# A change to a kernel

A Trainium2 kernel in Tile. Each change is traced through the code before it is run; then its result is given, and at the end why.

## The inputs

From the reference program:

~~~python
D_MODEL = 2048
BATCH = 1
SEQ = 256
DEPTH = 2
DEC_BATCH = 8
DEC_SEQ = 1
PAST_LEN = 2048
PAGE_SIZE = 128
N_MIXERS = 2
N_CONV_LAYERS = (DEPTH + 1) // N_MIXERS
N_HGRN_LAYERS = DEPTH // N_MIXERS
D_CONV = D_MODEL
CONV_WIDTH = 31
HGRN_EXPAND = 128
HGRN_HEADS = D_MODEL // HGRN_EXPAND
HGRN_DK = HGRN_EXPAND
HGRN_DV = D_MODEL // HGRN_HEADS
CHUNK = 64
D_FF = 5632
FFN_WIDTH = 3
EPS = 1e-6
kernel_name = "hybrid_conformer_hgrn2_convffn_step"
_drawn_inputs = setup_inputs
def setup_inputs(seed: int = 0) -> dict:
    key = jax.random.key(seed)
    ks = jax.random.split(key, 32)
    def nrm(k, shape, scale):
        return jax.random.normal(k, shape, dtype=jnp.float32) * scale
    D = D_MODEL
    return {
        'x_prompt': nrm(ks[0], (BATCH, SEQ, D), 1.0),
        'x_sample': nrm(ks[1], (DEC_BATCH, DEC_SEQ, D), 1.0),
        'state_conv': nrm(ks[2], (N_CONV_LAYERS, DEC_BATCH, CONV_WIDTH - 1, D_CONV), 0.5),
        'state_hgrn': nrm(ks[3], (N_HGRN_LAYERS, DEC_BATCH, HGRN_HEADS, HGRN_DK, HGRN_DV), 0.3),
        'state_ffn': nrm(ks[4], (DEPTH, DEC_BATCH, FFN_WIDTH - 1, 2 * D_FF), 1.0),
        'norm_mix': 1.0 + nrm(ks[5], (DEPTH, D), 0.02),
        'norm_ffn': 1.0 + nrm(ks[6], (DEPTH, D), 0.02),
        'norm_final': 1.0 + nrm(ks[7], (D,), 0.02),
        'conv_w_pw1': nrm(ks[8], (N_CONV_LAYERS, D, 2 * D_CONV), D ** -0.5),
        'conv_b_pw1': nrm(ks[9], (N_CONV_LAYERS, 2 * D_CONV), 0.02),
        'conv_w_dw': nrm(ks[10], (N_CONV_LAYERS, CONV_WIDTH, D_CONV), CONV_WIDTH ** -0.5),
        'conv_b_dw': nrm(ks[11], (N_CONV_LAYERS, D_CONV), 0.02),
        'conv_ln_g': 1.0 + nrm(ks[12], (N_CONV_LAYERS, D_CONV), 0.02),
        'conv_ln_b': nrm(ks[13], (N_CONV_LAYERS, D_CONV), 0.02),
        'conv_w_pw2': nrm(ks[14], (N_CONV_LAYERS, D_CONV, D), D_CONV ** -0.5),
        'conv_b_pw2': nrm(ks[15], (N_CONV_LAYERS, D), 0.02),
        'hgrn_w_q': nrm(ks[16], (N_HGRN_LAYERS, D, HGRN_HEADS * HGRN_DK), D ** -0.5),
        'hgrn_w_f': nrm(ks[17], (N_HGRN_LAYERS, D, HGRN_HEADS * HGRN_DK), D ** -0.5),
        'hgrn_w_i': nrm(ks[18], (N_HGRN_LAYERS, D, HGRN_HEADS * HGRN_DV), D ** -0.5),
        'hgrn_w_g': nrm(ks[19], (N_HGRN_LAYERS, D, D), D ** -0.5),
        'hgrn_w_o': nrm(ks[20], (N_HGRN_LAYERS, D, D), D ** -0.5),
        'hgrn_lb_raw': nrm(ks[21], (N_HGRN_LAYERS, HGRN_HEADS * HGRN_DK), 1.0),
        'hgrn_norm_g': 1.0 + nrm(ks[22], (N_HGRN_LAYERS, D), 0.02),
        'ffn_w_up': nrm(ks[23], (DEPTH, D, 2 * D_FF), D ** -0.5),
        'ffn_w_dw': nrm(ks[24], (DEPTH, FFN_WIDTH, 2 * D_FF), FFN_WIDTH ** -0.5),
        'ffn_b_dw': nrm(ks[25], (DEPTH, 2 * D_FF), 0.02),
        'ffn_w_down': nrm(ks[26], (DEPTH, D_FF, D), D_FF ** -0.5),
    }
def setup_inputs(seed=0):
    import zlib
    import numpy as np
    out = dict(_drawn_inputs(seed))
    spreads = {}
    factors = {'norm_final': 7.904,
     'conv_ln_g': 3.535,
     'conv_ln_b': 3.67,
     'hgrn_norm_g': 22.235,
     'ffn_b_dw': 2.981,
     'norm_ffn': 2.761,
     'conv_b_pw2': 4.614}
    for name, (base, spread) in spreads.items():
        noise = np.random.default_rng([zlib.crc32(name.encode()), seed]).standard_normal(out[name].shape)
        drawn = base * np.exp(spread * noise) if base else spread * noise
        out[name] = __import__('jax').numpy.asarray(drawn.astype(out[name].dtype))
    for name, factor in factors.items():
        out[name] = (out[name] * factor).astype(out[name].dtype)
    return out
~~~

## The kernel

This version passes the check below. Parts that the changes do not touch are left out, as marked.

~~~python
from contextlib import ExitStack
from itertools import zip_longest
import concourse.bass as bass
import concourse.tile as tile
from concourse import mybir
from concourse._compat import with_exitstack
F32 = mybir.dt.float32
F32R = mybir.dt.float32r
I32 = mybir.dt.int32
AF = mybir.ActivationFunctionType
ALU = mybir.AluOpType
AX = mybir.AxisListType
PSUM = bass.MemoryType.PSUM
DRAM = bass.MemoryType.DRAM
P = 128
D = 2048
KT = D // P
SEQ = 256
NB = 8
T = SEQ + NB
CW = 31
HEADS = 16
DFF = 5632
FT = DFF // P
CHUNKS = 4
FC = FT // CHUNKS
EPS = 1e-6
LV = [0, 1, 2, 4, 8, 16, 32]
_FIELDS = [
    ("norm_mix", 2 * KT), ("lb_raw", KT), ("b_pw1", 2 * KT), ("b_dw", KT), ("ln_g", KT), ("ln_b", KT), ("b_pw2", KT),
    ("norm_ffn", 2 * KT), ("norm_final", KT), ("hgrn_g", KT), ("w_dw", KT * CW),
    ("ffn_w", 2 * 2 * FT * 3), ("ffn_b", 2 * 2 * FT),
]
COL, NPAR = {}, 0
# ... lines 35 to 41 stand in the diff
TAPS, TAPS_LAST = (8, 17, CW), (7, 14, 18)
FAR_PE = TAPS_LAST[2]
B = 32
NL = len(LV) - 1
GATE_AFTER = (3, 4, 6, 7, 9, 10, 12, 13, 15)
HGRN, _g = [], 0
for _h in range(HEADS):
    HGRN += [("hf", _h), ("hq", _h), ("hi", _h)]
    if _h in GATE_AFTER:
        HGRN.append(("hg", _g))
        _g += 1
HGRN += [("hg", _h) for _h in range(_g, HEADS)]
@with_exitstack
def kernel_body(ctx: ExitStack, tc: tile.TileContext, a: dict):
    nc = tc.nc
    vec, act, pe, pool = nc.vector, nc.scalar, nc.tensor, nc.gpsimd
    ctx.enter_context(tc.manual_schedule(engines={mybir.EngineType.PE, mybir.EngineType.Activation, mybir.EngineType.DVE, mybir.EngineType.Pool}))
    cp = ctx.enter_context(tc.tile_pool(name="cp", bufs=1))
    sp = ctx.enter_context(tc.tile_pool(name="sp", bufs=1))
    wp = ctx.enter_context(tc.tile_pool(name="wp", bufs=3))
    ps = None
    def bank(name):
        return ps.tile([P, 512], F32, tag="pt", name=name)
    def stat_bank(name):
        return bank(name) if conv else ps.tile([P, 512], F32, tag="st", name=name, bufs=1)
    xall = cp.tile([P, KT, T], F32, tag="x", name="x")
    x = [xall[:, k, :] for k in range(KT)]
    par = cp.tile([P, NPAR], F32, tag="par", name="par")
    cst = cp.tile([P, P + len(LV) * 64], F32, tag="cst", name="cst")
    ones = cp.tile([P, P], F32, tag="ones", name="ones")
    vec.memset(ones, 1.0)
    near = COL["w_dw"]
    nc.sync.dma_start(par[:, :near], a["par"][:, :near])
    ident = cst[:, :P]
    def pcol(name, i):
        c = COL[name] + i
        return par[:, c : c + 1]
    order = []
    for i in range(KT):
        order += [("pw1", i), ("pw1", KT + i)]
    order += [("pw2", i) for i in range(KT)]
    def ffn_order(layer):
        ups = [[(f"up{layer}", j) for f in range(c * FC, c * FC + FC) for j in (f, FT + f)] for c in range(CHUNKS)]
        dns = [[(f"dn{layer}", c * KT + n) for n in range(KT)] for c in range(CHUNKS)]
        seq = ups[0]
        for c in range(1, CHUNKS):
            seq = seq + ups[c] + dns[c - 1]
        return seq + dns[-1]
    order += ffn_order(0)
    order += HGRN
    order += [("ho", i) for i in range(KT)]
    order += ffn_order(1)
    raw, parts = {}, {}
    cnt = dict(load=0, hi=0, lo=0, use=0)
    def depth(key):
        return FC if key[0].startswith("dn") else KT
    def load(between=None):
        if cnt["load"] < len(order):
            key = order[cnt["load"]]
            w = wp.tile([P, KT, P], F32, tag="w", name=f"w_{key[0]}_{key[1]}")
            src = a[key[0]][key[1]].rearrange("p (k m) -> p k m", m=P)
            if between is None:
                nc.sync.dma_start(w[:, : depth(key), :], src)
            else:
                for k in range(0, KT, 4):
                    between(k)
                    nc.sync.dma_start(w[:, k : k + 4, :], src[:, k : k + 4, :])
            raw[key] = w
            cnt["load"] += 1
    def split_hi():
        if cnt["hi"] < len(order):
            key = order[cnt["hi"]]
            cnt["hi"] += 1
            if key in NATIVE:
                parts[key] = (raw.pop(key), None)
# ... lines 117 to 119 left out
            act.copy(wh[:, :kk, :], raw[key][:, :kk, :])
            parts[key] = (wh, None)
    def split_lo():
        if cnt["lo"] < len(order):
# ... lines 124 to 130 left out
            vec.tensor_tensor(out=wl[:, :kk, :], in0=raw.pop(key)[:, :kk, :], in1=wh.bitcast(F32)[:, :kk, :], op=ALU.subtract)
# ... lines 132 to 136 left out
    def later(slots, fn, last=False, first=False):
        todo[slots][0 if first else 2 if last else 1].append(fn)
    def turn():
        todo.append(([], [], []))
# ... lines 141 to 146 left out
    def step(pt, ww, k, last, rhs, full):
        wh, wl = ww
        if wl is None:
            pe.matmul(pt[:, :T], wh[:, k, :], full[k], start=(k == 0), stop=last)
# ... lines 151 to 154 left out
        pe.matmul(pt[:, :T], wl[:, k, :], rh, start=False, stop=last)
    def slot(keys, rhs, full=None, ahead=AHEAD):
# ... lines 157 to 159 left out
        for key in keys:
            assert order[cnt["use"]] == key, (order[cnt["use"]], key)
            cnt["use"] += 1
            pts.append((bank(f"p_{key[0]}_{key[1]}"), parts.pop(key)))
# ... lines 164 to 177 left out
    def rsqrt_steps(y, v, t):
        yi = y.bitcast(I32)
        yield vec.tensor_scalar(out=yi, in0=v.bitcast(I32), scalar1=1, scalar2=None, op0=ALU.arith_shift_right)
        yield vec.tensor_scalar(out=yi, in0=yi, scalar1=-1.0, scalar2=float(0x5F3759DF), op0=ALU.mult, op1=ALU.add)
        for _ in range(3):
            yield vec.tensor_tensor(out=t, in0=v, in1=y, op=ALU.mult)
            yield vec.scalar_tensor_tensor(out=t, in0=t, scalar=-0.5, in1=y, op0=ALU.mult, op1=ALU.mult)
            yield vec.scalar_tensor_tensor(out=y, in0=t, scalar=1.5, in1=y, op0=ALU.add, op1=ALU.mult)
# ... lines 186 to 188 left out
    class Stats:
        def __init__(self, name, apart=False):
            self.name, self.n, self.apart = name, 0, apart
            self.y = sp.tile([P, T], F32, tag="rstd", name=f"rstd_{name}", bufs=2)
        def square(self, src):
            sq = sp.tile([P, T], F32, tag="sq", name=f"sq_{self.name}_{self.n}", bufs=3)
            act.activation(sq, src, AF.Square)
            return sq
        def add(self, sq):
            self.last = sq
            if self.n == KT - 1 and self.apart:
                return
            if self.n == 0:
                self.acc = sp.tile([P, T], F32, tag="acc", name=f"acc_{self.name}")
                self.first = sq
            else:
                vec.tensor_tensor(out=self.acc, in0=self.first if self.n == 1 else self.acc, in1=sq, op=ALU.add)
            self.n += 1
        def finish(self, pt=None):
            if pt is None:
                pt = stat_bank(f"st_{self.name}")
                pe.matmul(pt[:, :T], ones, self.acc, start=True, stop=True)
            v = sp.tile([P, T], F32, tag="nv", name=f"nv_{self.name}")
            t = sp.tile([P, T], F32, tag="nt", name=f"nt_{self.name}")
            vec.tensor_scalar(out=v, in0=pt[:, :T], scalar1=1.0 / D, scalar2=EPS, op0=ALU.mult, op1=ALU.add)
            rsqrt(self.y, v, t)
    def high(k, src, name, scale=None, h=None):
        if h is None:
            h = sp.tile([P, T], F32R, tag=f"h{k}", name=f"h_{name}_{k}")
        if scale is None:
            act.copy(h, src)
        else:
            act.activation(h, src, AF.Identity, scale=scale)
        return h
    def low(k, src, h, name, scale=None, lo=None):
        if lo is None:
            lo = sp.tile([P, T], F32R, tag=f"l{k}", name=f"l_{name}_{k}")
        if scale is None:
            vec.tensor_tensor(out=lo, in0=src, in1=h.bitcast(F32), op=ALU.subtract)
        else:
            vec.scalar_tensor_tensor(out=lo, in0=src, scalar=scale, in1=h.bitcast(F32), op0=ALU.mult, op1=ALU.subtract)
        return h, lo
    def residual(n, pt, st, hl, name, scale, bias=None):
        hold = {}
        def add():
            if bias is None:
                vec.tensor_tensor(out=x[n], in0=x[n], in1=pt[:, :T], op=ALU.add)
            else:
                vec.scalar_tensor_tensor(out=x[n], in0=pt[:, :T], scalar=bias, in1=x[n], op0=ALU.add, op1=ALU.add)
            if st is not None:
                hold["sq"] = st.square(x[n])
            if hl is not None:
                hl.append(high(n, x[n], name, scale(n)))
            elif st is not None:
                act.activation(x[n], x[n], AF.Identity, scale=pcol("norm_final", n))
        def rest():
            if hl is not None:
                hl[n] = low(n, x[n], hl[n], name, scale(n))
            if st is not None:
                st.add(hold["sq"])
        later(0, add)
        later(0, rest, last=True)
    lb = cp.tile([P, KT], F32, tag="lb", name="lb")
    lbc = cp.tile([P, KT], F32, tag="lbc", name="lbc")
    def lower_bounds():
        r = par[:, COL["lb_raw"] : COL["lb_raw"] + KT].unsqueeze(2)
        e = cp.tile([P, KT, 1], F32, tag="e", name="e")
        vec.tensor_reduce(out=lb, in_=r, axis=AX.X, op=ALU.max)
        vec.tensor_tensor(out=e, in0=r, in1=lb.unsqueeze(2), op=ALU.subtract)
        act.activation(e, e, AF.Exp)
        vec.tensor_reduce(out=lb, in_=e, axis=AX.X, op=ALU.add)
        vec.reciprocal(lb, lb)
        vec.tensor_tensor(out=e, in0=e, in1=lb.unsqueeze(2), op=ALU.mult)
        vec.tensor_tensor(out=lb, in0=e[:, :, 0], in1=e[:, :, 0], op=ALU.subtract)
# ... lines 263 to 269 stand in the diff
        load(lambda k: nc.sync.dma_start(xall[:, k : k + 4, :], a["x"][:, k : k + 4, :]))
        upto("load", load, 2)
        nc.sync.dma_start(par[:, near:], a["par"][:, near:])
        upto("load", load, 3)
        nc.sync.dma_start(cstate, a["cs"])
        st = Stats("mix0")
        xr = []
        for k in range(KT):
            sq = st.square(x[k])
            t = sp.tile([P, T], F32, tag=f"h{k}", name=f"xr{k}")
            vec.tensor_scalar(out=t, in0=x[k], scalar1=pcol("norm_mix", k), scalar2=None, op0=ALU.mult)
            st.add(sq)
            xr.append(t)
        csum = gp.tile([P, KT, NB], F32, tag="csum", name="csum")
        ulast = gp.tile([P, KT, CW - 1 + NB], F32, tag="ulast", name="ulast")
        wall = par[:, COL["w_dw"] : COL["w_dw"] + KT * CW].rearrange("p (k j) -> p k j", j=CW)
        def conv_state():
            vec.tensor_tensor(out=cstate, in0=cstate, in1=wall[:, :, : CW - 1].unsqueeze(3).to_broadcast((P, KT, CW - 1, NB)),
                              op=ALU.mult)
            n = CW - 1
            while n > 1:
                half = n // 2
                vec.tensor_tensor(out=cstate[:, :, :half, :], in0=cstate[:, :, :half, :],
                                  in1=cstate[:, :, half : 2 * half, :], op=ALU.add)
# ... lines 294 to 300 stand in the diff
            pool.memset(t[:, : CW - 1], 0.0)
        def square(i):
            sq = m["sq", i] = sp.tile([P, T], F32, tag="sq", name=f"sq_ln_{i}", bufs=3)
            act.activation(sq, c[i], AF.Square)
# ... lines 305 to 317 stand in the diff
                vec.tensor_tensor(out=sg, in0=pg[:, :T], in1=st.y, op=ALU.mult)
                pg = sg
            act.activation(sg, pg[:, :T], AF.Sigmoid, bias=pcol("b_pw1", KT + i))
        def glu(i, pa):
            sg = m.pop(("sg", i))
            u = us[i % 3][:, CW - 1 :]
            if i == 0:
                vec.tensor_tensor(out=u, in0=pa[:, :T], in1=st.y, op=ALU.mult)
                pa = u
            vec.scalar_tensor_tensor(out=u, in0=pa[:, :T], scalar=pcol("b_pw1", i), in1=sg, op0=ALU.add, op1=ALU.mult)
            m[i] = u
            act.copy(ulast[:, i, :], u[:, SEQ - CW + 1 :])
        def weight(i, d):
            return pcol("w_dw", i * CW + CW - 1 - d)
        def tap(i, dst, d, first):
            vec.scalar_tensor_tensor(out=dst[:, d - first : SEQ - first], in0=m[i][:, : SEQ - d], scalar=weight(i, d),
                                     in1=dst[:, d - first : SEQ - first], op0=ALU.mult, op1=ALU.add)
# ... lines 335 to 352 stand in the diff
                out = two
                if lo > top:
                    out = gp.tile([P, 2, SEQ - TAPS_LAST[1]], F32, tag="more", name=f"more{i}_{lo}", bufs=2)[:, :, : SEQ - top]
                for d in range(lo, hi):
                    act.activation(out[:, d - lo, :], padded[:, CW - 1 + top - d : CW - 1 + SEQ - d], AF.Identity, scale=weight(i, d))
                if lo > top:
                    pool.tensor_tensor(out=two[:, : hi - lo, :], in0=two[:, : hi - lo, :], in1=out[:, : hi - lo, :], op=ALU.add)
# ... lines 360 to 372 stand in the diff
            m["taps", i] = m["taps", i][n:]
# ... lines 374 to 395 stand in the diff
            for d in range(FAR_PE, CW):
                diag[d] = free[:, d - FAR_PE, :]
                act.activation(diag[d], ident, AF.Identity, scale=weight(KT - 1, d))
        def diagonal_taps():
            u = m[KT - 1]
# ... lines 401 to 425 stand in the diff
            for k in range(KT):
                g = gp.tile([P, T], F32, tag=f"xg{k}", name=f"xg{k}")
                vec.tensor_tensor(out=g, in0=xr[k], in1=st.y, op=ALU.mult)
                xg.append(g)
        xhl = []
        def high_parts():
            xhl.extend(high(k, xg[k], "xg") for k in range(KT))
        def low_parts():
            xhl[:] = [low(k, xg[k], xhl[k], "xg") for k in range(KT)]
        later(0, normalise, last=True)
        later(2, conv_state, last=True)
        later(2, high_parts, last=True)
        later(3, low_parts)
        for i in range(KT):
            first = i == 0
            if i == 1:
                nc.sync.dma_start(cst, a["cst"])
                nc.sync.dma_start(a["o_conv_old"], a["cs"][:, :, 1:, :])
            pa, = slot([("pw1", i)], xhl, xr if first else xg)
            pg, = slot([("pw1", KT + i)], xhl, xr if first else xg, ahead=AHEAD if i < KT - 1 else 0)
            later(0, lambda i=i, pg=pg: sigmoid(i, pg), first=True)
            later(0, lambda i=i, pa=pa: (glu(i, pa), begin_sums(i)), first=True)
            if 0 < i < KT - 1:
                later(0, lambda i=i: end_sums(i - 1))
            if i == KT - 1:
                later(0, diagonal_taps)
                later(0, lambda i=i: (products(i, CW), taps(i, CW), end_sums(i), square(i)), last=True)
                continue
            later(0, lambda i=i: products(i, 2), first=True)
# ... lines 455 to 475 stand in the diff
        p1 = bank("p_mu")
        p2 = bank("p_var")
        for pt, own, last in (p1, m["d"], c[-1]), (p2, m["q"], m["sq", KT - 1]):
            pe.matmul(pt[:, :T], ones, own, start=True, stop=False)
            pe.matmul(pt[:, :T], ones, last, start=False, stop=True)
        act.activation(tmp, p1[:, :T], AF.Square, scale=1.0 / D)
        act.mul(mu, p1[:, :T], 1.0 / D)
        vec.scalar_tensor_tensor(out=var, in0=p2[:, :T], scalar=1.0 / D, in1=tmp, op0=ALU.mult, op1=ALU.subtract)
        vec.tensor_scalar(out=var, in0=var, scalar1=EPS, scalar2=None, op0=ALU.add)
        upto("hi", split_hi, cnt["use"] + 3)
        halves = [tuple(z[:, lo : lo + T // 2] for z in (rl, var, tmp)) for lo in (0, T // 2)]
        for _ in zip(*[rsqrt_steps(*z) for z in halves]):
            pass
        hl = []
        lows = gp.tile([P, KT, T], F32R, tag="cstate", name="lows")
        for i in range(KT):
            vec.tensor_tensor(out=c[i], in0=c[i], in1=mu, op=ALU.subtract)
            vec.tensor_tensor(out=c[i], in0=c[i], in1=rl, op=ALU.mult)
            act.activation(c[i], c[i], AF.Silu, scale=pcol("ln_g", i), bias=pcol("ln_b", i))
            hl.append(high(i, c[i], "ln", h=gp.tile([P, T], F32R, tag=f"xg{i}", name=f"h_ln_{i}")))
            if i == KT // 2:
                upto("lo", split_lo, cnt["use"] + 3)
        def lowers():
            for i in range(KT):
                hl[i] = low(i, c[i], hl[i], "ln", lo=lows[:, i, :])
        later(0, lowers)
        st = Stats("ffn0")
        nxt = []
        for g in [[0, 1]] + [[n] for n in range(2, KT)]:
            pts = slot([("pw2", n) for n in g], hl, c)
            for n, pt in zip(g, pts):
                residual(n, pt, st, nxt, "ffn0", lambda k: pcol("norm_ffn", k), pcol("b_pw2", n))
        flush()
        hl = nxt
    ps = ctx.enter_context(tc.tile_pool(name="ps", bufs=6, space=PSUM))
    conv = False
    def conv_ffn(layer, hl, rs, scale):
        rstd = rs.y
        with ExitStack() as ph:
            fp = ph.enter_context(tc.tile_pool(name="fp", bufs=2))
            f1 = ph.enter_context(tc.tile_pool(name="f1", bufs=1))
            old = [f1.tile([P, 2 * FT, NB], F32, tag=f"old{r}", name=f"old{layer}_{r}") for r in range(2)]
            pre = f1.tile([P, 2 * FT, NB], F32, tag="pre", name=f"pre{layer}")
            new = f1.tile([P, 2 * FT, 2 + NB], F32, tag="new", name=f"new{layer}")
            wv = par[:, COL["ffn_w"] + layer * 2 * FT * 3 : COL["ffn_w"] + (layer + 1) * 2 * FT * 3].rearrange(
                "p (j r) -> p j r", r=3)
            for r in range(2):
                nc.sync.dma_start(old[r], a["fs"][layer, r])
            nc.sync.dma_start(a["o_ffn_old"][layer], old[1])
            def state():
                vec.tensor_tensor(out=pre, in0=old[0], in1=wv[:, :, 0:1].to_broadcast((P, 2 * FT, NB)), op=ALU.mult)
                vec.tensor_tensor(out=old[0], in0=old[1], in1=wv[:, :, 1:2].to_broadcast((P, 2 * FT, NB)), op=ALU.mult)
                vec.tensor_tensor(out=pre, in0=pre, in1=old[0], op=ALU.add)
            later(0, rs.finish, last=True)
            later(0, state, last=True)
            def half(j, which):
                pt, = slot([(f"up{layer}", j)], hl)
                h = fp.tile([P, T], F32, tag="h" + which, name=f"H{layer}_{j}")
                cc = fp.tile([P, T], F32, tag="c" + which, name=f"C{layer}_{j}")
                def evac():
                    vec.tensor_tensor(out=h, in0=pt[:, :T], in1=rstd, op=ALU.mult)
                    act.activation(cc, h, AF.Identity, scale=wv[:, j, 2:3], bias=pcol("ffn_b", layer * 2 * FT + j))
                    act.copy(new[:, j, :], h[:, SEQ - 2 :])
                def conv():
                    for d in (1, 2):
                        vec.scalar_tensor_tensor(out=cc[:, d:SEQ], in0=h[:, : SEQ - d], scalar=wv[:, j, 2 - d : 3 - d],
                                                 in1=cc[:, d:SEQ], op0=ALU.mult, op1=ALU.add)
                    vec.tensor_tensor(out=cc[:, SEQ:], in0=cc[:, SEQ:], in1=pre[:, j, :], op=ALU.add)
                later(0, evac)
                later(1, conv)
                return cc
            def up(f):
                gh = fp.tile([P, T], F32R, tag="gh", name=f"gh{layer}_{f}", bufs=2 * FC)
                gl = fp.tile([P, T], F32R, tag="gl", name=f"gl{layer}_{f}", bufs=2 * FC)
# ... lines 550 to 552 left out
                def gate():
                    vec.tensor_tensor(out=cu, in0=cg, in1=cu, op=ALU.mult)
                    act.copy(gh, cu)
                later(1, gate)
                later(1, lambda: vec.tensor_tensor(out=gl, in0=cu, in1=gh.bitcast(F32), op=ALU.subtract), last=True)
                return gh, gl
            st = Stats(f"after{layer}", apart=scale is None)
            nxt = None if scale is None else []
            def down(ch, g):
                end = ch == CHUNKS - 1
                for n in range(KT):
                    pt, = slot([(f"dn{layer}", ch * KT + n)], g)
                    residual(n, pt, st if end else None, nxt if end else None, f"after{layer}", scale)
# ... lines 566 to 576 left out
    hl, st = conv_ffn(0, hl, st, lambda k: pcol("norm_mix", KT + k))
    with ExitStack() as ph:
        hp = ph.enter_context(tc.tile_pool(name="hp", bufs=2))
        h1 = ph.enter_context(tc.tile_pool(name="h1", bufs=1))
        dp = ph.enter_context(tc.tile_pool(name="dp", bufs=2, space=DRAM))
        rstd = st.y
        later(0, st.finish, last=True)
        by_level = cst[:, P:].rearrange("p (l t) -> p l t", t=64)
        for r in (B, 3 * B):
            act.copy(by_level[r : r + B, :NL, :B], by_level[r : r + B, :NL, B:])
        mask = by_level[:, :NL, :B].unsqueeze(1).to_broadcast((P, 2, NL, B))
# ... lines 588 to 593 left out
        def windows():
            for tag in ("acc", "nv"):
                z = sp.tile([P, T], F32, tag=tag, name=f"alone_{tag}")
                vec.memset(z, 0.0)
                alone.append(z)
            m["pos"] = ps.tile([P, 512], F32, tag="st", name="pos", bufs=1)
# ... lines 600 to 609 left out
        def normal(pt, tag, name):
            z = hp.tile([P, T], F32, tag=tag, name=name)
            vec.tensor_tensor(out=z, in0=pt[:, :T], in1=rstd, op=ALU.mult)
            return z
        def forget(h, pt):
# ... lines 615 to 621 left out
            act.activation(k, z, AF.Sigmoid, scale=-1.0)
            act.activation(z, z, AF.Sigmoid)
            act.activation(k, k, AF.Identity, scale=lbc[:, h : h + 1])
            act.activation(gated_by(1), z[:, :SEQ].rearrange("p (n s) -> p n s", s=2), AF.Identity,
                           scale=lbc[:, h : h + 1], bias=lb[:, h : h + 1])
            act.activation(fs, z[:, SEQ:], AF.Identity, scale=lbc[:, h : h + 1], bias=lb[:, h : h + 1])
# ... lines 628 to 631 left out
        def doubling(h, lo, hi):
            d = heads[h]
            if lo == 1:
                qk = d["qk"]
                q = qk[:, 0, :]
                vec.tensor_tensor(out=q, in0=d.pop("zq"), in1=q, op=ALU.mult)
                two = lambda t: t[:, :SEQ].rearrange("p (n s) -> p n s", s=2)
                vec.tensor_tensor(out=two(qk[:, 1, :]), in0=two(q), in1=gated_by(1), op=ALU.mult)
# ... lines 640 to 642 left out
            while b < hi:
                n = SEQ // (2 * b)
                g = G[b]
                if 2 * b < SEQ:
                    vec.tensor_tensor(out=gated_by(2 * b), in0=g[:, 0, :, 1].rearrange("p (n s) -> p n s", s=2),
                                      in1=g[:, 1, :, 0].rearrange("p (n s) -> p n s", s=2), op=ALU.mult)
                    R[2 * b] = h1.tile([P, 2, T], F32, tag=f"R{2 * b}", name=f"R{2 * b}_{h}")
                    old, new = (t[:, :, :SEQ].rearrange("p r (n m) -> p r n m", m=b) for t in (R[b], R[2 * b]))
                    vec.tensor_tensor(out=new, in0=old, op=ALU.mult,
                                      in1=g.rearrange("p r n s -> p r (n s)").unsqueeze(3).to_broadcast((P, 2, 2 * n, b)))
                else:
                    K = d["K"] = h1.tile([P, P], F32, tag="K", name=f"K_{h}")
                    vec.tensor_scalar(out=K, in0=R[b][:, 1, :b], scalar1=g[:, 1, 0, 0:1], scalar2=None, op0=ALU.mult)
                b *= 2
        def value(h, pt):
            d = heads[h]
            v = d["v"] = hp.tile([P, T], F32, tag="v", name=f"v{h}")
            act.copy(v, pt[:, :T])
# ... lines 661 to 668 left out
        def turned():
# ... lines 670 to 673 left out
            act.copy(rtok[:, :2], pr[:, : 2 * P].rearrange("p (i t) -> p i t", i=2)[:, :, 0])
            act.copy(rtok[:NB, 2:3], pr[:NB, 2 * P : 2 * P + 1])
        def rows(h):
# ... lines 677 to 679 left out
            act.activation(vs, pv[:NB, 2 * P : 3 * P], AF.Identity, scale=rtok[:NB, 2:3])
            V = d["V"] = hp.tile([P, 2, P], F32, tag="V", name=f"V{h}", bufs=1)
            for i in range(2):
                act.activation(V[:, i, :], pv[:, i * P : (i + 1) * P], AF.Identity, scale=rtok[:, i : i + 1])
# ... lines 684 to 687 left out
        def scores(h):
            d = heads[h]
            R, qk, K = d["R"], d["qk"], d["K"]
            pl = d["pl"] = ps.tile([P, 2, NL, B], F32, tag="pl", name=f"pl{h}", bufs=1)
            pa = d["pa"] = bank(f"pa{h}")
            for l, b in enumerate(LV[:NL]):
# ... lines 694 to 709 left out
            for i, k in enumerate((K, R[128][:, 1, P:SEQ])):
                pe.transpose(pa[:, (2 + i) * P : (3 + i) * P], k, ident)
        def select(h):
# ... lines 713 to 715 left out
            act.copy(Kt, pa[:, 2 * P :].rearrange("p (i k) -> p i k", i=2))
            for hf in range(2):
                act.copy(W[:64, hf, 64:], pa[hf * 64 : hf * 64 + 64, P : P + 64])
            A1 = d["A1"] = hp.tile([P, P], F32, tag="A1", name=f"A1_{h}", bufs=1)
            act.copy(A1, pa[:, :P])
            for r in range(0, P, 64):
                act.copy(W[r : r + B, :, r + B : r + 64], pa[r : r + B, P + 64 : 2 * P].rearrange("p (o t) -> p o t", o=2))
            vec.tensor_tensor(out=pl, in0=pl, in1=mask, op=ALU.mult)
            wd = heads[h]["wd"] = hp.tile([P, 2, B], F32, tag="wd", name=f"wd{h}", bufs=1)
            vec.tensor_reduce(out=wd, in_=pl.rearrange("p o l t -> p o t l"), axis=AX.X, op=ALU.add)
        def place(h):
            for r in range(0, P, B):
                act.copy(AT[h % 2][r : r + B, :, r : r + B], heads[h]["wd"][r : r + B])
        def decay(h):
# ... lines 730 to 732 left out
            act.copy(d["ks"], d["qk"][:, 2, SEQ:])
            act.copy(alone[h % 2][:, HEADS - 1 : 32 * NB : 32], d["qk"][:, 0, SEQ:])
            for b in range(NB):
                act.activation(sm[:, b, :], sm[:, b, :], AF.Identity, scale=fs[:, b : b + 1])
        def sample_state(h):
            d = heads[h]
            k, sm, vb = d["ks"], d["sm"], d["vb"]
            for b in range(NB):
                yield vec.scalar_tensor_tensor(out=sm[:, b, :], in0=vb[:, b, :], scalar=k[:, b : b + 1], in1=sm[:, b, :],
                                               op0=ALU.mult, op1=ALU.add)
# ... lines 743 to 760 left out
        def squares(h):
# ... lines 762 to 768 left out
            act.copy(So, po[:, 2 * P : 3 * P])
            nc.sync.dma_start(a["o_hp"][h], So)
        def head_norm(h):
# ... lines 772 to 775 left out
            vec.tensor_scalar(out=ss, in0=ss, scalar1=1.0 / P, scalar2=EPS, op0=ALU.mult, op1=ALU.add)
# ... lines 777 to 780 left out
        def normed(h):
# ... lines 782 to 784 left out
            for i in range(2):
                act.activation(on[:, i, :], po[:, i * P : (i + 1) * P], AF.Identity, scale=rr[:, i : i + 1])
# ... lines 787 to 792 left out
        def columns(h):
            act.copy(o2[:, h, :SEQ], heads[h].pop("pot")[:, :SEQ])
# ... lines 795 to 799 left out
        def gated(h):
            assert heads[h]["done"]
            z, s = heads[h]["zg"], heads[h]["gs"]
            vec.scalar_tensor_tensor(out=s, in0=z, scalar=pcol("hgrn_g", h), in1=s, op0=ALU.mult, op1=ALU.mult)
            heads[h]["gated"] = True
            vec.tensor_copy(gss[:, h, :], s[:, SEQ:])
            vec.tensor_tensor(out=o2[:, h, :SEQ], in0=o2[:, h, :SEQ], in1=s[:, :SEQ], op=ALU.mult)
        def sample_rows():
            m["rows"] = hp.tile([P, P], F32, tag="on", name="sample_rows", bufs=1)
            act.copy(m["rows"], m["pos"][:, :P])
# ... lines 810 to 812 left out
        def sample_squares():
            m["sq"] = hp.tile([P, P], F32, tag="ssq", name="sample_sq", bufs=1)
            act.activation(m["sq"], m["pc"][:, :P], AF.Square)
        def sample_sum():
            m["ps"] = bank("p_so")
            pe.matmul(m["ps"][:, :P], ones, m["sq"], start=True, stop=True)
        def sample_norm():
            two = hp.tile([P, 2, P], F32, tag="V", name="sample_two", bufs=1)
            r, v = two[:, 0, :], two[:, 1, :]
            vec.tensor_scalar(out=v, in0=m["ps"][:, :P], scalar1=1.0 / P, scalar2=EPS, op0=ALU.mult, op1=ALU.add)
            rsqrt(r, v, m["sq"])
            turn = lambda t: t.rearrange("p (g j h) -> p g j h", g=NG, h=HEADS)
            vec.tensor_tensor(out=o2[:, :, SEQ:].rearrange("p h (j g) -> p g j h", g=NG), in0=turn(m["pc"][:, :P]), in1=turn(r),
                              op=ALU.mult)
# ... lines 827 to 840 left out
        def parted(last):
            lo, hi = len(ohl), last + 1
            for h in range(lo, hi):
                ohl.append(high(h, o2[:, h, :], "o", h=next(his)))
            for h in range(lo, hi):
                ohl[h] = low(h, o2[:, h, :], ohl[h], "o", lo=next(los))
        def samples_gated(lo, hi):
            assert all(heads[h]["gated"] for h in range(lo, hi))
            vec.tensor_tensor(out=o2[:, lo:hi, SEQ:], in0=o2[:, lo:hi, SEQ:], in1=gss[:, lo:hi, :], op=ALU.mult)
        for name, h in HGRN:
# ... lines 851 to 853 left out
            elif name == "hq":
                if h == 0:
                    later(0, turned, last=True)
                    later(1, windows, last=True)
                later(0, lambda h=h, pt=pt: query(h, pt), first=True)
                later(0, lambda h=h: doubling(h, 1, 4), last=True)
            elif name == "hi":
                later(0, lambda h=h, pt=pt: value(h, pt), first=True)
                later(0, lambda h=h: doubling(h, 4, SEQ))
                later(1, lambda h=h: flip(h), last=True)
                later(1, lambda h=h: scores(h), last=True)
                later(2, lambda h=h: rows(h), first=True)
                later(2, lambda h=h: select(h))
                later(2, lambda h=h: place(h), last=True)
                later(3, lambda h=h: decay(h))
                later(3, lambda h=h: outputs(h), last=True)
                later(4, lambda h=h: squares(h), first=True)
                later(4, lambda h=h: sample_state_and_norm(h))
                if h < HEADS - 1:
                    later(5, lambda h=h: sample_outputs(h), last=True)
                later(5, lambda h=h: normed(h))
                later(6, lambda h=h: flop(h), last=True)
                later(7, lambda h=h: columns(h), first=True)
                if h == HEADS - 1:
                    later(4, lambda: sample_outputs(HEADS - 1), last=True)
                    later(5, sample_rows, first=True)
                    later(5, sample_columns, last=True)
                    later(6, sample_squares, first=True)
                    later(6, sample_sum, last=True)
                    later(7, sample_norm)
                    later(7, lambda: samples_gated(0, HEADS - 2), last=True)
                    later(8, lambda: samples_gated(HEADS - 2, HEADS), last=True)
# ... lines 886 to 893 left out
        for g in [[k] for k in range(KT)]:
            pts = slot([("ho", k) for k in g], hl, [o2[:, h, :] for h in range(HEADS)])
            for k, pt in zip(g, pts):
                residual(k, pt, st, nxt, "ffn1", lambda k: pcol("norm_ffn", KT + k))
# ... lines 898 to 900 left out
    with ExitStack() as ph:
        yp = ph.enter_context(tc.tile_pool(name="yp", bufs=1))
# ... lines 903 to 910 left out
        pt = ps.tile([P, 512], F32, tag="st", name="p_ss", bufs=1)
        for i in range(2):
            turn_back(i, 0, bank(f"p_y{i}_0"))
        for i in range(3):
            for src, first in (st.acc, True), (st.last, False):
                if i < 2:
                    pe.matmul(pt[:, i * P : i * P + 1], src[:, i * P : (i + 1) * P], ones[:, :1], start=first, stop=not first)
                else:
                    pe.matmul(pt[:, SEQ:T], ones, src[:, SEQ:], start=first, stop=not first)
        for i in range(2):
            turn_back(i, 1, ps.tile([P, 512], F32, tag="pl", name=f"p_y{i}_1", bufs=1))
        steps, r = [], []
        for s, w in (pt[:, 0:SEQ:P], 2), (pt[:, SEQ:T], NB):
            v, t, z = (yp.tile([P, w], F32, tag=f"{name}{w}", name=f"final_{name}{w}") for name in "vtr")
            vec.tensor_scalar(out=v, in0=s, scalar1=1.0 / D, scalar2=EPS, op0=ALU.mult, op1=ALU.add)
            steps.append(rsqrt_steps(z, v, t))
            r.append(z)
        for _ in zip(*steps):
# ... lines 929 to 932 left out
        for c in range(4):
            d = slice(c * Q, (c + 1) * Q)
            act.activation(y[0][:, d], turned[0, c], AF.Identity, scale=r[0][:, 0:1])
            vec.tensor_scalar(out=y[1][:, d], in0=turned[1, c], scalar1=r[0][:, 1:2], scalar2=None, op0=ALU.mult)
            if c == 1:
                vec.tensor_tensor(out=ys, in0=xall[:, :, SEQ:], in1=r[1].unsqueeze(1).to_broadcast((P, KT, NB)), op=ALU.mult)
# ... lines 939 to 951 left out
def _layout(inputs):
    import numpy as np
    g = {n: np.asarray(v) for n, v in inputs.items()}
    def tiles(w):
        k, n = w.shape
# ... lines 957 to 975 left out
    cols = {
        "w_dw": g["conv_w_dw"][0].T.reshape(KT, P, CW).transpose(1, 0, 2).reshape(P, KT * CW),
        "b_pw1": chans(g["conv_b_pw1"]), "b_dw": chans(g["conv_b_dw"]), "ln_g": chans(g["conv_ln_g"]),
# ... lines 979 to 984 left out
    m["par"] = np.ascontiguousarray(np.concatenate([cols[n] for n, _ in _FIELDS], axis=1))
# ... lines 986 to 1007 left out
def kernel(**inputs):
# ... lines 1009 to 1012 left out
    aps = {n[3:]: nc.dram_tensor(n, v.shape, mybir.dt.from_np(v.dtype), kind="ExternalInput").ap() for n, v in arrays.items()}
    for n, shape in _OUT_SHAPES.items():
        aps[n] = nc.dram_tensor(n, shape, F32, kind="ExternalOutput").ap()
# ... lines 1016 to 1019 left out
~~~

## The check

Each version is built for the chip and then run in the instruction-level simulator with its race detector on. The run must end, and the outputs must be finite and agree with the reference within bounds. A version can fail by a data race, a semaphore race, a deadlock, NaN or inf, wrong values, a read of memory that it has not written, or a refusal by the build. The simulator fills memory that was never written with NaN and refuses most reads of bytes that still belong to an earlier tile. Tile gives a tile its slot at its first write; tiles of one tag take their slots in the order in which the code first writes them, while other ready work may be reordered; a deadlock over slots is found when the kernel is built. The race detector takes semaphore waits and drains, with what follows from them, as order. Queue order serves between TensorE's matmuls and transposes, except in the row-tile case below; on another engine it does not order a compute instruction's write after an earlier compute instruction's read, whatever the distance. It also counts as data races, when nothing orders them, two engines on one PSUM bank and 32-partition quadrant, reads included; two matmuls from different row tiles of one tiling mode into one bank and quadrant; and two Pool instructions in which different Q7 cores both read or both write the same 16 partitions, the cores being counted from each operand's start partition. A wait on an engine's compute instruction covers its earlier compute instructions. Most reads of SBUF or PSUM bytes last written under another tensor's name are refused, padding included.

## Change 1, to the kernel above

~~~diff
--- before.py
+++ after.py
@@ -35,7 +35,7 @@
 for _n, _w in _FIELDS:
     COL[_n] = NPAR
     NPAR += _w
-SPLIT = {KT + i for i in range(3, KT)} | {i for i in range(5, KT - 1, 2)}
+SPLIT = {KT + i for i in range(3, KT)} | {6, 9, 12}
 NATIVE = {("pw1", n) for n in range(2 * KT) if n not in SPLIT} | {("pw2", 0), ("pw2", 1), ("ho", 0)}
 AHEAD = 2
 LOADS = 4
@@ -263,7 +263,7 @@
         vec.tensor_scalar(out=lbc, in0=lb, scalar1=-1.0, scalar2=1.0, op0=ALU.mult, op1=ALU.add)
     with ExitStack() as ph:
         gp = ph.enter_context(tc.tile_pool(name="gp", bufs=1))
-        ps = ph.enter_context(tc.tile_pool(name="ps_conv", bufs=4, space=PSUM))
+        ps = ph.enter_context(tc.tile_pool(name="ps_conv", bufs=3, space=PSUM))
         conv = True
         cstate = gp.tile([P, KT, CW - 1, NB], F32, tag="cstate", name="cstate")
         lower_bounds()
@@ -294,7 +294,8 @@
                 if n % 2:
                     vec.tensor_tensor(out=cstate[:, :, 0, :] if half > 1 else csum, in0=cstate[:, :, 0, :], in1=cstate[:, :, n - 1, :], op=ALU.add)
                 n = half
-        NM = 4
+            vec.tensor_tensor(out=csum, in0=csum, in1=par[:, COL["b_dw"] : COL["b_dw"] + KT].unsqueeze(2).to_broadcast((P, KT, NB)),
+                              op=ALU.add)
         c, m = [], {}
         us = [gp.tile([P, CW - 1 + T], F32, tag=f"u{i}", name=f"u{i}") for i in range(3)]
         for t in us:
@@ -305,13 +306,15 @@
         def summed(i):
             sq = m.pop(("sq", i))
             if i == 0:
-                m["d"] = gp.tile([P, T], F32, tag="dsum", name="dsum")
-                m["q"] = gp.tile([P, T], F32, tag="qsum", name="qsum")
-                vec.tensor_copy(m["d"], c[i])
-                vec.tensor_copy(m["q"], sq)
-            else:
-                vec.tensor_tensor(out=m["d"], in0=m["d"], in1=c[i], op=ALU.add)
-                vec.tensor_tensor(out=m["q"], in0=m["q"], in1=sq, op=ALU.add)
+                both = ps.tile([P, 2, SEQ], F32, tag="dq", name="dq", bufs=1)
+                for r, z in enumerate("dq"):
+                    m[z] = both[:, r, :], gp.tile([P, T], F32, tag=z + "sum", name=z + "sum")
+            for z, t in zip("dq", (c[i], sq)):
+                for own, cols in (m[z][0], slice(0, SEQ)), (m[z][1][:, SEQ:], slice(SEQ, T)):
+                    if i == 0:
+                        vec.tensor_copy(own, t[:, cols])
+                    else:
+                        vec.tensor_tensor(out=own, in0=own, in1=t[:, cols], op=ALU.add)
         def sigmoid(i, pg):
             sg = m["sg", i] = gp.tile([P, T], F32, tag="sg", name=f"sg{i}", bufs=2)
             if i == 0:
@@ -335,18 +338,21 @@
         def begin_sums(i):
             u, last = m[i], i == KT - 1
             odd_from, top, end = TAPS_LAST if last else TAPS
-            even = m["even", i] = ps.tile([P, 512], F32, tag="even", name=f"even{i}", bufs=2)[:, :T]
+            even = m["even", i] = ps.tile([P, 512], F32, tag="even", name=f"even{i}", bufs=2)[:, :SEQ]
             odd = m["odd", i] = ps.tile([P, 512], F32, tag="odd", name=f"odd{i}", bufs=2)[:, odd_from:SEQ]
-            act.activation(even, u, AF.Identity, scale=weight(i, 0), bias=pcol("b_dw", i))
+            act.activation(even, u[:, :SEQ], AF.Identity, scale=weight(i, 0), bias=pcol("b_dw", i))
             act.activation(odd, u[:, : SEQ - odd_from], AF.Identity, scale=weight(i, odd_from))
+            far = m["far", i] = gp.tile([P, SEQ], F32, tag="far", name=f"far{i}", bufs=2)
+            if i < 2:
+                pool.memset(far, 0.0)
+            else:
+                act.mul(far, m["m0"][:, :SEQ], -1.0)
+            ci = gp.tile([P, T], F32, tag=f"c{i}", name=f"c{i}")
+            c.append(ci)
             m["two", i] = gp.tile([P, 2, SEQ - TAPS_LAST[1]], F32, tag="two", name=f"two{i}")[:, :, : SEQ - top]
             m["products", i] = [(d, min(d + 2, end)) for d in range(top, end, 2)]
             near = [d for d in range(1, odd_from)], [d for d in range(odd_from + 1, top)]
             m["taps", i] = [t for pair in zip_longest(*near) for t in ((even, pair[0], 0), (odd, pair[1], odd_from)) if t[1]]
-        def opened(i):
-            far = m["far", i] = gp.tile([P, T], F32, tag="far", name=f"far{i}", bufs=2)
-            vec.tensor_scalar(out=far[:, :SEQ], in0=m["m0"][:, :SEQ], scalar1=-1.0, scalar2=None, op0=ALU.mult)
-            vec.tensor_tensor(out=far[:, SEQ:], in0=csum[:, i, :], in1=m["m0"][:, SEQ:], op=ALU.subtract)
         def products(i, n):
             top, two, padded = SEQ - m["two", i].shape[-1], m["two", i], us[i % 3]
             for lo, hi in m["products", i][:n]:
@@ -360,13 +366,9 @@
             m["products", i] = m["products", i][n:]
             if m["products", i]:
                 return
-            if i == KT - 1:
-                for r in range(2):
-                    far = m["far", i][:, top:SEQ]
-                    pool.tensor_tensor(out=far, in0=far, in1=two[:, r, :], op=ALU.add)
-            else:
-                far = m["far", i] = gp.tile([P, T], F32, tag="far", name=f"far{i}", bufs=2)[:, top:SEQ]
-                pool.tensor_tensor(out=far, in0=two[:, 0, :], in1=two[:, 1, :], op=ALU.add)
+            far = m["far", i][:, top:]
+            for r in range(2):
+                pool.tensor_tensor(out=far, in0=far, in1=two[:, r, :], op=ALU.add)
         def taps(i, n):
             for t in m["taps", i][:n]:
                 tap(i, *t)
@@ -374,22 +376,13 @@
         def end_sums(i):
             assert not m.pop(("taps", i)) and not m.pop(("products", i))
             even, odd, far = m.pop(("even", i)), m.pop(("odd", i)), m.pop(("far", i))
-            near = slice(SEQ - odd.shape[-1], SEQ)
-            ci = gp.tile([P, T], F32, tag=f"c{i}", name=f"c{i}")
-            c.append(ci)
+            near = SEQ - odd.shape[-1]
+            vec.tensor_tensor(out=c[i][:, :SEQ], in0=even, in1=far, op=ALU.add)
+            vec.scalar_tensor_tensor(out=c[i][:, SEQ:], in0=m[i][:, SEQ:], scalar=weight(i, 0), in1=csum[:, i, :],
+                                     op0=ALU.mult, op1=ALU.add)
+            vec.tensor_tensor(out=c[i][:, near:SEQ], in0=odd, in1=c[i][:, near:SEQ], op=ALU.add)
             if i == KT - 1:
-                vec.tensor_tensor(out=ci, in0=even, in1=far, op=ALU.add)
-                vec.tensor_tensor(out=ci[:, near], in0=odd, in1=ci[:, near], op=ALU.add)
-                vec.tensor_tensor(out=ci[:, FAR_PE:SEQ], in0=ci[:, FAR_PE:SEQ], in1=m["pt"][:, FAR_PE:SEQ], op=ALU.add)
-                return
-            top = SEQ - far.shape[-1]
-            if i > NM:
-                vec.tensor_tensor(out=ci, in0=even, in1=m["m0"], op=ALU.subtract)
-            else:
-                vec.tensor_copy(ci, even)
-            vec.tensor_tensor(out=ci[:, near], in0=odd, in1=ci[:, near], op=ALU.add)
-            vec.tensor_tensor(out=ci[:, SEQ:], in0=ci[:, SEQ:], in1=csum[:, i, :], op=ALU.add)
-            vec.tensor_tensor(out=ci[:, top:SEQ], in0=ci[:, top:SEQ], in1=far, op=ALU.add)
+                vec.tensor_tensor(out=c[i][:, FAR_PE:SEQ], in0=m["pt"][:, FAR_PE:SEQ], in1=c[i][:, FAR_PE:SEQ], op=ALU.add)
         diag = {}
         def diagonals():
             free = gp.tile([P, CW - FAR_PE, P], F32, tag="cstate", name="diag")
@@ -401,25 +394,20 @@
             pt = m["pt"] = bank("p_taps")
             for d in range(FAR_PE, CW):
                 pe.matmul(pt[:, d:SEQ], diag[d], u[:, : SEQ - d], start=(d == FAR_PE), stop=(d == CW - 1))
-        def gathered(i):
-            ci = c[i]
-            if i == 1:
-                m["s"] = sp.tile([P, T], F32, tag="acc", name="s0")
-                vec.tensor_tensor(out=m["s"], in0=c[0], in1=c[1], op=ALU.add)
-            elif 1 < i < NM:
-                vec.tensor_tensor(out=m["s"], in0=m["s"], in1=ci, op=ALU.add)
-            if i == NM - 1:
-                later(0, centre, last=True)
-            if i > NM:
-                summed(i)
         def centre():
             pm = bank("pm0")
-            pe.matmul(pm[:, :T], ones, m["s"], start=True, stop=True)
+            pe.matmul(pm[:, :T], ones, c[0], start=True, stop=True)
             m["m0"] = gp.tile([P, T], F32, tag="m0", name="m0")
-            act.mul(m["m0"], pm[:, :T], 1.0 / (NM * P))
+            act.mul(m["m0"], pm[:, :T], 1.0 / P)
+            later_tiles = csum[:, 2:, :]
+            vec.tensor_tensor(out=later_tiles, in0=later_tiles, in1=m["m0"][:, SEQ:].unsqueeze(1).to_broadcast((P, KT - 2, NB)), op=ALU.subtract)
         def catch_up(j):
             vec.tensor_tensor(out=c[j], in0=c[j], in1=m["m0"], op=ALU.subtract)
             square(j)
+        def collected():
+            for z in "dq":
+                act.copy(m[z][1][:, :SEQ], m[z][0])
+                m[z] = m[z][1]
         xg = []
         def normalise():
             st.finish()
@@ -455,21 +443,22 @@
             later(0, lambda i=i: (products(i, 2), taps(i, 8)))
             later(1, lambda i=i: (products(i, CW), taps(i, CW)))
             if i == KT - 2:
-                later(1, lambda i=i: (end_sums(i), square(i), gathered(i), opened(i + 1)), last=True)
+                later(1, lambda i=i: (end_sums(i), square(i), summed(i), collected()), last=True)
                 continue
-            if i > NM:
+            if i < 2:
+                later(4 + i, lambda i=i: catch_up(i), last=True)
+                later(5 + i, lambda i=i: summed(i))
+            else:
                 later(3, lambda i=i: square(i), first=True)
-            later(3, lambda i=i: gathered(i))
+                later(3, lambda i=i: summed(i), last=True)
+            if i == 0:
+                later(3, centre, last=True)
             if i == KT - 3:
                 later(0, diagonals, last=True)
-            if i == NM:
-                for j in range(NM + 1):
-                    later(3 + j, lambda j=j: catch_up(j), last=True)
-                    later(4 + j, lambda j=j: summed(j))
         flush()
         nc.sync.dma_start(a["o_conv_new"], ulast)
         upto("load", load, cnt["use"] + 3)
-        mu = gp.tile([P, T], F32, tag="far", name="mu", bufs=2)
+        mu = gp.tile([P, T], F32, tag="m0", name="mu")
         var = sp.tile([P, T], F32, tag="nv", name="var")
         tmp = sp.tile([P, T], F32, tag="nt", name="tmp")
         rl = sp.tile([P, T], F32, tag="rstd", name="rstd_ln", bufs=2)
~~~

### Trace

1. The hunks in order.
 - `SPLIT`: the pw1 value tiles that are split become 6, 9, 12; the other value tiles are native fp32. Touches the weight pool `wp`.
 - `ps_conv` goes from `bufs=4` to `bufs=3` (tag `pt`).
 - `conv_state` adds `b_dw` to all of `csum`; `NM` goes.
 - `summed` keeps its running sums in a one-buffer PSUM tile `dq` `[P, 2, 256]`, with the 8 sample columns in SBUF tiles `dsum`/`qsum`.
 - `begin_sums`: `even` narrows to 256 columns, `far` is filled here (Pool zero for i<2, otherwise ACT -m0), and `c{i}` is declared here. `opened` goes.
 - `products`: Pool adds both halves of `two` into `far[:, top:]` for every i.
 - `end_sums`: three writes to `c[i]`, plus `p_taps` for i=15.
 - `gathered` goes; `centre` uses `c[0]` alone and shifts `csum[:, 2:]`; `collected` is new.
 - The loop schedule is new; `mu` moves to tag `m0`.

2. PSUM space. Tags: `pt` 3, `even` 2, `odd` 2, `dq` 1, which is 8 banks. `dq` is 2·256·4 = 2048 bytes, exactly one bank. In SBUF `far` shrinks by 32 bytes twice and `mu` reuses `m0`'s bytes, so nothing grows.

3. Turn numbering. Calling pw1 value tile i slot 2i and its gate tile slot 2i+1, work registered after slot 2i+1 with `later(n)` runs in slot 2i+2+n. Lines 132-136, 141-146 and 164-177 are left out, so the exact interleaving inside a slot is not visible. The pre-loop `later(0..3)` entries run in slots 0 to 3.

4. Can three `pt` banks form a cycle? Slot 0 takes p_pw1_0 and `st_mix0`; slot 1 takes p_pw1_16. Slot 2 needs a bank for p_pw1_1: `st_mix0` is freed by the VectorE `tensor_scalar` in `finish`, and p_pw1_0 by `glu(0)`, whose inputs are matmuls already issued and `st.y`. In a middle trip slot 2i+2 holds pa(i), pg(i) and pa(i+1); slot 2i+3 needs one of the banks of pg(i) and pa(i), freed by `sigmoid(i)` and `glu(i)` in slot 2i+2 (`first=True`). `pm0` in slot 5 joins pa(2), pg(2), and pa(1), pg(1) were released in slot 4. At the tail `diagonal_taps` follows `sigmoid(15)` and `glu(15)`; p_mu and p_var can use the two banks those free, and p_taps is freed by `end_sums(15)`. No release needs a later TensorE instruction.

5. Is `m0` present when `begin_sums(2)` reads it? `centre` is i=0, `later(3)`: slot 5. `begin_sums(2)` runs in slot 6. `end_sums(0)` is registered by i=1 at `later(0)`: slot 4, so `c[0]` is complete for the `pm0` matmul. `catch_up(0)` overwrites `c[0]` in slot 6, after that matmul's read, a write-after-read that Tile tracks.

6. Is `csum` right at each reader? `conv_state` runs in slot 2: 30→15→7→3→1, the last odd step writing `csum`, then the bias add. `par[:, b_dw]` lies before `near` and is loaded by the first DMA. `end_sums(0)` (slot 4) and `end_sums(1)` (slot 6) read columns 0 and 1, which `csum[:, 2:, :]` leaves alone; `catch_up` subtracts m0 from them later. `end_sums(2)` is slot 8, after the shift in slot 5. Sample value = w0·u + state + bias (- m0): the same as the old sum, since `even` no longer carries those columns and the bias came from it.

7. Prompt columns. `c = even + far` over 256 columns, `far` fully written at start (0 or -m0) and added to from `top`=17 (14 for i=15). `two[:, r, :]` has width 256-top, equal to `far[:, top:]`. For i=15 `range(14, 18, 2)` covers taps 14-17 and `p_taps` covers 18-30, read on 18:256, which the first matmul (d=18) wrote. Every tile is shifted by m0 once: 0 and 1 by `catch_up`, the rest by `far` and `csum`. A shift common to all channels drops out of the layer norm.

8. Are `summed` calls complete and ordered? summed(0) slot 7 creates `dq`, by `tensor_copy`. summed(2) is slot 9 last; `catch_up(1)` is slot 9 and summed(1) slot 10, after creation. Tile 13: square and summed in slot 31; tile 14: `later(1)` from slot 29, also slot 31, queued after tile 13. `collected` closes that tuple, so sums of 0-14 are copied out. Tile 15 enters by the `last` matmuls with `c[-1]` and `m["sq", 15]`. After `collected`, `m["d"]` is the whole `[P, T]` SBUF tile: 0:256 by ACT, 256:264 by VectorE. No column is left as NaN.

9. `sq` has three buffers; the worst case is slot 9 with squares 2 and 1 live. Slot 31 has 13 and 14, tile 15 follows. No stall.

10. Bank conflicts on `dq`: VectorE alone touches it until `collected`, where ACT reads both halves after summed(14). Those accesses are in one tile, and Tile inserts the wait between engines. Each VectorE instruction has one PSUM input: `own` with an SBUF `t`, `even` with `far`, `odd` with `c[i]`, `p_taps` with `c[i]`. The Trainium skill's PSUM page allows one PSUM tensor input per VectorE instruction, and the writes are 4-byte.

11. Slots of `far`, `even`, `two`. `begin_sums(3)` in slot 8 takes far(1)'s slot, released by `end_sums(1)` in slot 6. `even` follows the same cadence. `two` has one buffer: products(i-1) ends in slot 2i+1, products(i) starts in slot 2i+2. `begin_sums(15)` is in the flush, after `end_sums(14)` in slot 31.

12. Pool operands. `memset(far)` and the adds are SBUF only and cover all partitions from 0, so each Q7 core stays on its own 16. The second add reads what the first wrote on the same core; `two` from ACT and the -m0 fill from ACT get Tile's waits. The old path for i=15 had the same two-step form, and the dependency is tracked by the `far` tile itself.

13. Does reusing tag `m0` for `mu` hit a live tile? The last read of `m0` is `act.mul(far, m0, -1.0)` for i=15; `mu` is first written by `act.mul(mu, p1 ...)` after `p1`, which depends on `c[15]`. The release precedes it.

14. Native weights 5, 7, 11, 13 hold a `wp` slot until their matmuls. The first six tiles in the order are all native, a denser case than any new run, where a split gate tile sits between. `xg` is the rhs for i>0. Native fp32 loses no accuracy. Lines 117-119 and 124-130 are left out, so the split buffers are not visible.

15. `u` read late: `end_sums(i)` in slot 2i+4 now reads `m[i][:, SEQ:]`; `glu(i+3)` rewrites that buffer in slot 2i+8.

16. Weighing. No printed line gives a failure. The riskiest new access is the `dq` bank, read-modify-written by VectorE and then read by ACT; `collected()` after `summed(14)` in one tuple closes it. Second is the third `pt` bank, closed by `glu`/`sigmoid` running first in the next turn. The forecast is a pass, with leftover doubt on the unseen `slot` body.

Verdict before the run: it passes the check (chance of passing: 83 in 100).

### Result

The version passed the check.

## Why change 1 passed

A near version read memory that it had not written, or went out of bounds:

~~~text
RuntimeError: Attempt to read data for sbuf tensor csum_186 (id: 51) accessed memory that's uninitialized
~~~

From that version to this one (the hunks that bear on the fault; 4 others are left out):

~~~diff
--- before.py
+++ after.py
@@ -348,5 +350,4 @@
             ci = gp.tile([P, T], F32, tag=f"c{i}", name=f"c{i}")
             c.append(ci)
-            vec.scalar_tensor_tensor(out=ci[:, SEQ:], in0=u[:, SEQ:], scalar=weight(i, 0), in1=csum[:, i, :], op0=ALU.mult, op1=ALU.add)
             m["two", i] = gp.tile([P, 2, SEQ - TAPS_LAST[1]], F32, tag="two", name=f"two{i}")[:, :, : SEQ - top]
             m["products", i] = [(d, min(d + 2, end)) for d in range(top, end, 2)]
@@ -378,4 +379,6 @@
             near = SEQ - odd.shape[-1]
             vec.tensor_tensor(out=c[i][:, :SEQ], in0=even, in1=far, op=ALU.add)
+            vec.scalar_tensor_tensor(out=c[i][:, SEQ:], in0=m[i][:, SEQ:], scalar=weight(i, 0), in1=csum[:, i, :],
+                                     op0=ALU.mult, op1=ALU.add)
             vec.tensor_tensor(out=c[i][:, near:SEQ], in0=odd, in1=c[i][:, near:SEQ], op=ALU.add)
             if i == KT - 1:
~~~

The most fragile point is the first read of `csum`. `conv_state` is its first producer; `centre` only shifts `csum[:, 2:, :]` in place later, in slot 5. It is registered before the loop as `later(2, conv_state, last=True)`, so it falls in slot 2, after that slot's earlier entries. `later(0, lambda i=i, pa=pa: (glu(i, pa), begin_sums(i)), first=True)`, registered for i=0 after slot 1, falls in the same slot but ahead of it.

In the near version `begin_sums` held `vec.scalar_tensor_tensor(out=ci[:, SEQ:], ..., in1=csum[:, i, :], ...)`. For i=0 that read is written in the code before any write of `csum`. No dependency can then order it after `conv_state`, and the simulator reported `csum_186` as uninitialized. The message names the tensor, so i=0 as the reader is likely rather than stated.

The passing version moves the operation into `end_sums`. `end_sums(0)` is registered by i=1 with `later(0, lambda i=i: end_sums(i - 1))` and runs in slot 4, after the tree sum and the bias add. Its sample inputs `m[i][:, SEQ:]` still stand there, since `us[0]` is rewritten only by `glu(3)` in slot 8.

The deciding rule is the check's: most reads of memory never written are refused, the near version's VectorE read of `csum` among them. The slot order comes from the code.

On a chip. No chip run of this version is shown, and a pass in the simulator leaves that open.

The trace in hindsight. The forecast was right. Step 6 decided it: `conv_state` in slot 2, `end_sums(0)` in slot 4, `end_sums(1)` in slot 6, and the shift of `csum[:, 2:, :]` in slot 5 before `end_sums(2)` in slot 8. All recount correctly. Step 16 ranked `dq` and the third `pt` bank as the riskiest places; the near version's message puts the sharper edge at `csum`, which step 6 had already closed. The result settles the doubts over three `pt` banks, the one-bank `dq` tile and the native weights. Steps 3, 4 and 14 leaned on the left-out `slot`, `turn` and split bodies.

To carry over. When an operand read moves between deferred callbacks, place the first trip's reader and the producer in their slots, including first and last order within one slot, and confirm that the producer's write comes earlier in the code.
